# A change to a kernel

A Trainium2 kernel in raw Bass. Each change is traced through the code before it is run; then its result is given, and at the end why.

## The inputs

From the reference program:

~~~python
D_MODEL = 1024
BATCH = 1
SEQ = 256
DEPTH = 2
CHUNK = 64
N_MIXERS = 2
N_SSM_LAYERS = (DEPTH + N_MIXERS - 1) // N_MIXERS
N_ATTN_LAYERS = DEPTH // N_MIXERS
SSM_GROUP = 16
SSM_GROUPS = D_MODEL // SSM_GROUP
SSM_STATE = 64
DT_MIN = 1e-3
DT_MAX = 1e-1
DIFF_HEAD_DIM = 64
DIFF_HEADS = D_MODEL // (2 * DIFF_HEAD_DIM)
V_HEAD_DIM = 2 * DIFF_HEAD_DIM
ROPE_THETA = 10000.0
Q_BLOCK = 128
N_EXPERT_GROUPS = 4
EXPERTS_PER_GROUP = 8
TOP_K = 2
D_EXPERT = D_MODEL // 4
EPS = 1e-6
kernel_name = "hybrid_s5_diffattn_hiermoe_stream"
_drawn_inputs = setup_inputs
def setup_inputs(seed: int = 0) -> dict:
    key = jax.random.key(seed)
    ks = jax.random.split(key, 32)
    f32 = jnp.float32
    def nrm(k, shape, scale):
        return jax.random.normal(k, shape, f32) * scale
    NA, NB, L = N_SSM_LAYERS, N_ATTN_LAYERS, DEPTH
    G, P, HG = SSM_GROUPS, SSM_STATE, SSM_GROUP
    NG, NE, F = N_EXPERT_GROUPS, EXPERTS_PER_GROUP, D_EXPERT
    D = D_MODEL
    n_idx = jnp.arange(P, dtype=f32)
    return {
        'x': nrm(ks[0], (BATCH, SEQ, D), 1.0),
        'norm_mix_g': 1.0 + nrm(ks[1], (L, D), 0.02),
        'norm_ffn_g': 1.0 + nrm(ks[2], (L, D), 0.02),
        'final_norm_g': 1.0 + nrm(ks[3], (D,), 0.02),
        'ssm_w_in': nrm(ks[4], (NA, D, D), D ** -0.5),
        'ssm_lam_re': -0.5 + nrm(ks[5], (NA, G, P), 0.01),
        'ssm_lam_im': math.pi * n_idx + nrm(ks[6], (NA, G, P), 0.01),
        'ssm_log_dt': jax.random.uniform(ks[7], (NA, G), f32, math.log(DT_MIN), math.log(DT_MAX)),
        'ssm_b_re': nrm(ks[8], (NA, G, P, HG), (0.5 / HG) ** 0.5),
        'ssm_b_im': nrm(ks[9], (NA, G, P, HG), (0.5 / HG) ** 0.5),
        'ssm_c_re': nrm(ks[10], (NA, G, HG, P), (0.5 / P) ** 0.5),
        'ssm_c_im': nrm(ks[11], (NA, G, HG, P), (0.5 / P) ** 0.5),
        'ssm_d': nrm(ks[12], (NA, D), 1.0),
        'ssm_w_glu': nrm(ks[13], (NA, D, 2 * D), D ** -0.5),
        'attn_w_qkv': nrm(ks[14], (NB, D, 3 * D), D ** -0.5),
        'attn_lambda_q1': nrm(ks[15], (NB, DIFF_HEAD_DIM), 0.1),
        'attn_lambda_k1': nrm(ks[16], (NB, DIFF_HEAD_DIM), 0.1),
        'attn_lambda_q2': nrm(ks[17], (NB, DIFF_HEAD_DIM), 0.1),
        'attn_lambda_k2': nrm(ks[18], (NB, DIFF_HEAD_DIM), 0.1),
        'attn_subln_g': 1.0 + nrm(ks[19], (NB, V_HEAD_DIM), 0.02),
        'attn_w_o': nrm(ks[20], (NB, D, D), D ** -0.5),
        'moe_w_router_group': nrm(ks[21], (L, D, NG), D ** -0.5),
        'moe_b_router_group': nrm(ks[22], (L, NG), 0.01),
        'moe_w_router_expert': nrm(ks[23], (L, D, NG, NE), D ** -0.5),
        'moe_b_router_expert': nrm(ks[24], (L, NG, NE), 0.01),
        'moe_w_gate': nrm(ks[25], (L, NG, NE, D, F), D ** -0.5),
        'moe_w_up': nrm(ks[26], (L, NG, NE, D, F), D ** -0.5),
        'moe_w_down': nrm(ks[27], (L, NG, NE, F, D), F ** -0.5),
    }
def setup_inputs(seed=0):
    import zlib
    import numpy as np
    out = dict(_drawn_inputs(seed))
    spreads = {}
    factors = {'final_norm_g': 3.013, 'ssm_lam_re': 8.0, 'attn_subln_g': 3.108}
    for name, (base, spread) in spreads.items():
        noise = np.random.default_rng([zlib.crc32(name.encode()), seed]).standard_normal(out[name].shape)
        drawn = base * np.exp(spread * noise) if base else spread * noise
        out[name] = __import__('jax').numpy.asarray(drawn.astype(out[name].dtype))
    for name, factor in factors.items():
        out[name] = (out[name] * factor).astype(out[name].dtype)
    return out
~~~

## The kernel

This version passes the check below. Parts that the changes do not touch are left out, as marked.

~~~python
import math
from contextlib import ExitStack
import numpy as np
import concourse.bass as bass
from concourse import mybir
F32 = mybir.dt.float32
I32 = mybir.dt.int32
BF16 = mybir.dt.bfloat16
ALU = mybir.AluOpType
ACT = mybir.ActivationFunctionType
AX = mybir.AxisListType
P = 128
# ... lines 13 to 15 left out
KD = D // P
EPS = 1e-6
SB = 4
M = T // SB
PAIRS = 32
PC = 32
OCT = 8
SEG = 8
# ... lines 24 to 52 left out
C_HALF = C_TURN + 1
# ... lines 54 to 58 left out
        at = next(n for n, (s, _) in enumerate(order) if not (s == LATE and i in dense) and not (s == SPLIT and i >= 6 * NQ) and not (s == SPLIT1 and i <= 6 * NQ + 16))
# ... lines 60 to 94 left out
def build(nc, a, out):
    with ExitStack() as ctx:
# ... lines 97 to 99 left out
        def sem(name):
            return ctx.enter_context(nc.semaphore(name))
# ... lines 102 to 115 left out
        before = con[:, C_BEFORE:C_ONES].bitcast(BF16)
# ... lines 117 to 120 left out
        Fw = part(0, 4096).rearrange("p (r c) -> p r c", r=PAIRS)
        W2 = part(4096, 8192).rearrange("p (i r c) -> p i r c", i=2, r=PAIRS)
        X = part(12288, 64 * M).rearrange("p (i l r h) -> p i l r h", i=2, l=SEG, r=PAIRS)
# ... lines 124 to 136 left out
        U4 = gains[:].rearrange("p a n -> p (a n)").rearrange("p (r m) -> p r m", r=PAIRS)
        gT = part(0, 2048).rearrange("p (c t) -> p c t", c=KD)
        bb1 = xr[:, 1, :, :].rearrange("p k q -> p (k q)")
        BB = [v.rearrange("p (r c) -> p r c", r=PAIRS) for v in (bb0, bb1)]
        pre = ring[:, 3:6, :].rearrange("p u n -> p (u n)")
        first_of, second_of = pre[:, 0:4096], ring[:, 2, :]
        W1 = [v.rearrange("p (i t j c) -> p i t j c", i=2, t=4, j=SB)
              for v in (first_of[:, 0:1024], second_of[:, 0:1024], first_of[:, 0:1024], second_of[:, 1024:2048])]
        Ps = first_of[:, 1024:1408].rearrange("p (i j r) -> p i j r", i=3, j=4)
        W1T = [v[:, 2048:4096].rearrange("p (i r c) -> p i r c", i=2, r=OCT) for v in (first_of, second_of)]
        Bn = pre[:, 4096:5120].rearrange("p (i r c) -> p i r c", i=2, r=PAIRS)
        mu = pre[:, 11264:12032].rearrange("p (i n r) -> p i n r", i=3, n=SEG)
        Bb = pre[:, 5120:6144].rearrange("p (i r c) -> p i r c", i=2, r=PAIRS)
        Cn = pre[:, 6144:7168].rearrange("p (i c s) -> p i c s", i=2, c=KD)
        Cc = pre[:, 7168:8192].rearrange("p (i r c) -> p i r c", i=2, r=PAIRS)
        Cb = pre[:, 8192:10240].rearrange("p (i r c) -> p i r c", i=2, r=PAIRS)
        Xs = [pre[:, 6144 + 1024 * n:7168 + 1024 * n].rearrange("p (i r m) -> p i r m", i=2, r=OCT) for n in range(PAIRS // OCT)]
# ... lines 154 to 162 left out
        V_AT = (2, 0, 0, 2)
        dense = part(0, 4096).rearrange("p (n r s c) -> p n r s c", n=8, r=OCT, s=SB)
# ... lines 165 to 227 left out
        at = part(9216, 512)
# ... lines 229 to 239 left out
        s_d = sem("d_in")
        s_con, s_x, s_lam, s_bc, s_router, s_gain0, s_gains, s_gain, s_att = (
            sem(n) for n in ("con_in", "x_in", "lam_in", "bc_in", "router_in", "gain0_in", "gains_in", "gain_in", "att_in"))
        landed = [sem(f"landed{u}") for u in range(SLOTN)]
        out_done = sem("out_done")
        dstep, pstep = sem("dve_steps"), sem("pool_steps")
        squares, var_ready, root_ready, normed = (sem(n) for n in ("squares", "var_ready", "root_ready", "normed"))
        hT_psum, hT_ready, hT_late = sem("hT_psum"), sem("hT_ready"), sem("hT_late")
        g_psum, g_kept = sem("g_psum"), sem("g_kept")
        h_back, p0_ready, p1_ready, r1_done, r2_done = (sem(n) for n in ("h_back", "p0_ready", "p1_ready", "r1_done", "r2_done"))
        mixed = sem("mixed")
        dt_ready, er_ready, arg_ready, sin_ready = (sem(n) for n in ("dt_ready", "er_ready", "arg_ready", "sin_ready"))
        lam_ready, lam_psum, c_psum, c_ready = (sem(n) for n in ("lam_ready", "lam_psum", "c_psum", "c_ready"))
        cleared, half_clear, rest_clear, warm = sem("cleared"), sem("half_clear"), sem("rest_clear"), sem("warm")
        u_done = sem("u_done")
        w1_ready, w1_first, w2_ready, w1_turned, w1T_ready = (
            sem(n) for n in ("w1_ready", "w1_first", "w2_ready", "w1_turned", "w1T_ready"))
        part_ready = sem("part_ready")
# ... lines 258 to 265 stand in the diff
        state = sem("state")
        y_done, gelu_ready, g_turned, g_ready = (sem(n) for n in ("y_done", "gelu_ready", "g_turned", "g_ready"))
        glu_done, sig_ready, glu_prod = sem("glu_done"), sem("sig_ready"), sem("glu_prod")
        logits_done, gate_sub, gate_exp, mask_ready, pos_done, cum_ready = (
            sem(n) for n in ("logits_done", "gate_sub", "gate_exp", "mask_ready", "pos_done", "cum_ready"))
        sel_ready, scw_ready, gathered, xg_low, xg_high = (
            sem(n) for n in ("sel_ready", "scw_ready", "gathered", "xg_low", "xg_high"))
        gate_done, gu_done, sil_ready, hid_ready, turned = (
            sem(n) for n in ("gate_done", "gu_done", "sil_ready", "hid_ready", "turned"))
        down_done, y0_ready, y1_ready, scat0, scat1 = (
            sem(n) for n in ("down_done", "y0_ready", "y1_ready", "scat0", "scat1"))
        back_ready, x_new, x_free = sem("back_ready"), sem("x_new"), sem("x_free")
        w_kept, hi_ready, rest_ready, mid_ready, split_ready = (
            sem(n) for n in ("w_kept", "hi_ready", "rest_ready", "mid_ready", "split_ready"))
        x_late, rope_ready = sem("x_late"), sem("rope_ready")
        qkv_done, qkv_kept, v_kept, qk_turned, qkT_ready = (
            sem(n) for n in ("qkv_done", "qkv_kept", "v_kept", "qk_turned", "qkT_ready"))
        lam_sum, lam_exp = sem("lam_sum"), sem("lam_exp")
        scores_done, peak_ready, exp_ready, att_ready, att_turned, attT_ready, av_done = (
            sem(n) for n in ("scores_done", "peak_ready", "exp_ready", "att_ready", "att_turned", "attT_ready", "av_done"))
        osq, ovar, oroot, o_ready, o_turned, oT_ready, wo_done = (
            sem(n) for n in ("osq", "ovar", "oroot", "o_ready", "o_turned", "oT_ready", "wo_done"))
        final_ready = sem("final_ready")
# ... lines 289 to 316 left out
        passing = [nc.dram_tensor(f"passing{b}", (P, 512), F32).ap() for b in range(4)]
        staged = [pre[:, 10752:11264], pre[:, 4096:4608], pre[:, 4608:5120], pre[:, 4096:4608]]
        def inputs_kept(copy, o, b):
            src = ps[:, V_AT[o] + b, :].rearrange("p (r i l h) -> p i l r h", r=4, i=2, l=SEG)
            pr = slice(OCT * o + 4 * b, OCT * o + 4 * b + 4)
            for i in range(2):
                copy(X[:, i, 0, pr, 1:SEG], src[:, i, SEG - 1, :, 0:SEG - 1])
                ins = copy(X[:, i, 1:SEG, pr, :], src[:, i, 0:SEG - 1, :, :])
# ... lines 325 to 327 left out
        def _(sp):
# ... lines 329 to 331 left out
            def columns(i, w, c0, kp):
                u = i if i < UNITS else slot_of(i)
                src = w.rearrange("(p k) n -> p k n" if kp else "(k p) n -> p k n", k=KD)
                sp.dma_start(win[u], src[:, :, c0:c0 + 512]).then_inc(landed[u], 16)
# ... lines 336 to 345 left out
            def whole(l, q, j):
# ... lines 347 to 351 left out
                src = w[e0:e0 + 2, :].rearrange("e (p n) -> p e n", p=P)
                if slot_of(i) in (SPLIT, SPLIT1):
                    for e in range(2):
                        sp.dma_start(halves[slot_of(i)][e], src[:, e, :]).then_inc(here, 16)
                else:
                    sp.dma_start(places[slot_of(i)].rearrange("p (e n) -> p e n", e=2), src).then_inc(here, 16)
            def glu(half, c):
                u = GLU_AT[half][c]
                src = a["ssm_w_glu"][0].rearrange("(k p) n -> p k n", k=KD)
                c0 = 1024 * half + 512 * c
                sp.dma_start(win[u], src[:, :, c0:c0 + 512]).then_inc(landed[u], 16)
            def restack(b):
# ... lines 364 to 373 stand in the diff
            restack(2)
            restack(3)
            glu(1, 0)
            sp.wait_ge(v_done, 8)
            sp.wait_ge(d_ready, 8)
            glu(0, 1)
            glu(1, 1)
            for l in range(2):
                sp.dma_start(ffg[:, l, :], a["norm_ffn_g"][l].rearrange("(k q) -> q k", k=KD)).then_inc(s_router, 16)
                sp.dma_start(wr[:, l, :, 0:NG], a["moe_w_router_group"][l].rearrange("(k p) n -> p k n", k=KD)).then_inc(s_router, 16)
# ... lines 384 to 388 left out
            sp.wait_ge(y_done, 4)
# ... lines 390 to 450 left out
        def _(pool):
            def pool_link(ins, n):
                ins.then_inc(pstep, 1)
                pool.wait_ge(pstep, n)
            def clear(v, pieces):
                n = v.shape[1] // pieces
                for k in range(pieces):
                    ins = pool.memset(v[:, n * k:n * k + n], 0.0)
                ins.then_inc(cleared, 1)
            clear(pre[:, 8192:10240], 2)
            clear(bb0, 1)
# ... lines 462 to 469 stand in the diff
                pw = lambda i: spread(Ps[:, i, :, pr].rearrange("p j r -> p r j"), 3, 16)
                cc = lambda i: spread(Cc[:, i, pr, :], 2, SB)
                for i in range(2):
                    n = 2 * o + i
                    pool.tensor_tensor(v4(t3), pw(0 if i == 0 else 2), cc(0), ALU.mult).then_inc(pstep, 1)
                    pool_link(pool.tensor_tensor(v4(t4), pw(1 if i == 0 else 0), cc(1), ALU.mult), 2 * n + 2)
                    pool.tensor_tensor(dense[:, n], v4(t3), v4(t4), ALU.subtract).then_inc(d_ready, 1)
                    pool.wait_ge(d_ready, n + 1)
            for half in range(2):
# ... lines 479 to 481 left out
        def _(act):
            def dma(dst, src, s):
                act.dma_start(dst, src).then_inc(s, 16)
            for g in range(2):
                at = slice(16 * g, 16 * g + 16)
# ... lines 487 to 492 left out
            def square(tt, src):
                act.activation(xr[:, tt, :, :].rearrange("p k q -> p (k q)"), src, ACT.Square,
                               accum_out=small[:, 8 + tt:9 + tt]).then_inc(squares, 1)
            def keep_turned(i, banks):
                for b in range(2):
                    if i == 0:
                        act.wait_ge(hT_psum, b + 1)
                    for k in (2 * b, 2 * b + 1):
                        ins = act.activation(hT[:, k, :], ps[:, banks + b, 256 * (k % 2):256 * (k % 2) + 256], ACT.Copy,
                                             scale=gq[:, i, k:k + 1])
# ... lines 503 to 509 left out
            def norm_raw(first):
                act.wait_ge(scat1, first)
                for tt in range(TT):
                    act.copy(x[:, tt, 512:1024], ps[:, 2 * tt + 1, :]).then_inc(x_late, 1)
# ... lines 514 to 528 left out
            def keep_tile(i, tt):
# ... lines 530 to 533 left out
                for k in range(4):
                    ins = act.activation(hT[:, k, tt * P:(tt + 1) * P], ps[:, TURN_AT[i][tt], P * k:P * k + P], ACT.Copy,
                                         scale=gain[:, k:k + 1])
# ... lines 537 to 549 left out
            act.copy(gq[:, 0, :], ps[:, 7, 0:KD]).then_inc(g_kept, 1)
            act.wait_ge(g_kept, 1)
            keep_turned(0, 0)
            act.wait_ge(arg_ready, 1)
            act.activation(lam[:, 5, :], lam[:, 5, :], ACT.Sin).then_inc(sin_ready, 1)
            act.activation(lam[:, 6, :], lam[:, 6, :], ACT.Sin).then_inc(sin_ready, 1)
            for n in range(4):
                ins = act.activation(part(8192 + 1024 * n, 1024), con[:, 0:1024], ACT.Copy, scale=0.0)
            ins.then_inc(rest_clear, 1)
            def keep_u(b):
                act.wait_ge(u_done, 2 * b + 2)
                if b == 3:
# ... lines 562 to 575 stand in the diff
                    for g in range(2):
                        for h in range(2):
                            dst = BB[i][64 * g:64 * g + 64, :, 16 * g:16 * g + 16].rearrange("p (t h) c -> p t h c", h=2)
                            src = Bb[64 * h:64 * h + 64, i, :, :].rearrange("p (t x) c -> p t x c", x=2)
                            act.copy(dst[:, :, h, :], src[:, :, g, :]).then_inc(block_b, 1)
            def swap_powers():
                act.wait_ge(pow_ready, 1)
                for g in range(2):
                    for h in range(2):
                        dst = Ps[64 * g:64 * g + 64, 0:2, :, :].rearrange("p i j (t h) -> p i j t h", h=2)
                        src = Pw[64 * h:64 * h + 64, 0:2, 1:5, :].rearrange("p i j (t x) -> p i j t x", x=2)
                        act.copy(dst[:, :, :, :, h], src[:, :, :, :, g]).then_inc(swapped_ready, 1)
                act.wait_ge(swapped_ready, 4)
                act.activation(Ps[:, 2, :, :], Ps[:, 1, :, :], ACT.Copy, scale=-1.0).then_inc(swapped_ready, 1)
                act.copy(mu[:, 0:2, 0, :], Ps[:, 0:2, 3, :]).then_inc(mu_first, 1)
            def multipliers(to, values):
                act.copy(to[:, 0:4:3], spread(values(0), 1, 2))
                act.copy(to[:, 2], values(1))
                act.activation(to[:, 1], values(1), ACT.Copy, scale=-1.0).then_inc(mu4_ready, 1)
            def keep_mu4():
                flat = mu4_flat.rearrange("p (n q r) -> p q n r", n=2, q=4)
                multipliers(flat, lambda i: mu[:, i, 0:SEG:SEG - 1, :])
                act.activation(mu[:, 2, :, :], mu[:, 1, :, :], ACT.Copy, scale=-1.0).then_inc(mu4_ready, 1)
            act.wait_ge(c_psum, 1)
            for i in range(2):
                act.copy(Cc[:, i, :, :].rearrange("p r c -> p (r c)"), ps[:, 4 + i, :]).then_inc(c_ready, 1)
            swap_powers()
            keep_u(0)
            def first(o):
# ... lines 605 to 608 left out
                for i in range(2):
                    act.copy(W1[o][:, i, :, 0, :], Bb[:, i, OCT * o:OCT * o + OCT, :].rearrange("p (t x) c -> p t (x c)", x=2)).then_inc(w1_first, 1)
            def keep_w1T(o, i):
# ... lines 612 to 614 left out
                src = ps[:, 4 + i, :].rearrange("p (r c) -> p r c", c=64)
                for g in range(2):
                    act.activation(W1T[o % 2][:, i, :, 64 * g:64 * g + 64], src, ACT.Copy,
                                   scale=con[:, C_HALF + g:C_HALF + g + 1]).then_inc(w1T_ready, 1)
            def keep_x(o, bs):
                for b in bs:
                    act.wait_ge(v_done, 2 * o + b + 1)
                    inputs_kept(act.copy, o, b).then_inc(v_in, 1)
            def own(half, js=range(SB)):
                act.wait_ge(k_ready, half + 1)
                act.wait_ge(cleared, 4 + half)
                for j in js:
                    for r in range(4):
                        kps = ps[32 * r:32 * r + 32, 6 + half, :].rearrange("p (q n) -> p q n", q=KD // 2)
                        dst = Fw[32 * j:32 * j + 32, 16 * half:16 * half + 16, :].rearrange("p (q a) n -> p q a n", a=4)
                        act.copy(dst[:, :, r, 32 * (3 - j):P], kps[:, :, 0:32 * (j + 1)]).then_inc(f_ready, 1)
            def spread_w2(n):
# ... lines 632 to 635 left out
                for g in range(2):
                    h = slice(64 * g, 64 * g + 64)
                    dst = W2[h, i, OCT * o:OCT * o + OCT, :].rearrange("p r (s c) -> p r s c", s=SB)[:, :, :, 16 * g:16 * g + 16]
                    ins = act.copy(dst, dense[h, n])
# ... lines 640 to 647 left out
            keep_w1T(1, 0)
            first(2)
            first(3)
            keep_x(0, (0, 1))
            keep_w1T(1, 1)
            spread_w2(1)
            keep_x(1, (0,))
            act.wait_ge(mu_ready, 1)
            act.wait_ge(v_in, 3)
            multipliers(ps[:, 0, 0:64].rearrange("p (q r) -> p q r", q=4), lambda i: mu[:, i, 0, 0:16])
# ... lines 658 to 676 stand in the diff
            def gelu(o):
                act.wait_ge(y_done, o + 1)
                if o >= 2:
                    act.wait_ge(g_turned, o - 1)
                act.activation(act_y[:, o % 2, :, :].rearrange("p s (r c) -> p r s c", r=4),
                               ps[:, o, :].rearrange("p (r s c) -> p r s c", r=4, s=SB), ACT.Gelu_apprx_tanh).then_inc(gelu_ready, 1)
            def keep_g(o):
                act.wait_ge(g_turned, o + 1)
                for c in range(2):
                    ins = act.copy(gT[:, 2 * o + c, :].rearrange("p (h l s) -> p s l h", h=SEG, s=SB),
                                   ps[:, o, :].rearrange("p (s c l h) -> p c s l h", s=SB, c=2, l=SEG)[:, c])
# ... lines 688 to 694 left out
            own(1)
# ... lines 696 to 716 left out
            def moe(l):
                act.activation(small[:, 40:41], small[:, 41:42], ACT.Exp)
                banks = [(tt, b) for tt in range(TT) for b in range(2)]
                def keep_part(i, done, counter, n):
                    tt, b = banks[n]
                    act.wait_ge(done, 4 * l + n + 1)
                    act.copy(parts[i][:, tt, :, 64 * b:64 * b + 64],
# ... lines 724 to 736 left out
                def keep_gathered():
                    for k in range(4, KD):
                        ins = act.activation(xg[:, k, :], ps[:, 5, P * (k - 4):P * (k - 4) + P], ACT.Copy,
                                             scale=gq[:, 2 * l + 1, k:k + 1])
# ... lines 741 to 744 left out
                for q in range(NQ):
# ... lines 746 to 748 left out
                    with act.Fori(0, passes) as p:
# ... lines 750 to 755 left out
                        if l == 0:
                            act.wait_ge(scat1, n + 1)
                            act.copy(turned_both, ps[:, 7, :]).then_inc(back_ready, 1)
                        else:
                            act.copy(hidT, ps[:, 7, 0:256]).then_inc(back_ready, 1)
                        act.wait_ge(gathered, 2 * n + 2 * l + 4)
                        keep_gathered()
                        if l == 0:
                            act.wait_ge(down_done, 2 * n + 3)
                            act.copy(yy[:, 512:1024], ps[:, 7, :]).then_inc(y1_ready, 1)
                        else:
                            m = m0 + p
                            act.wait_ge(y0_ready, n + 1)
                            act.copy(y_hi[:, 0:512], yy[:, 0:512]).then_inc(hi_ready, 1)
                            act.wait_ge(w_kept, m + 1)
                            act.wait_ge(down_done, 2 * n + 3)
                            act.activation(yy[:, 512:1024], ps[:, 7, :], ACT.Copy, scale=wcol).then_inc(y1_ready, 1)
                            act.wait_ge(y1_ready, n + 1)
                            act.copy(y_hi[:, 512:1024], yy[:, 512:1024]).then_inc(hi_ready, 1)
                            for half in range(2):
                                act.wait_ge(rest_ready, 2 * m + half + 1)
                                act.copy(y_mid[:, 512 * half:512 * half + 512], yy[:, 512 * half:512 * half + 512]).then_inc(mid_ready, 1)
# ... lines 778 to 785 left out
            def keep_v(tt, cs):
                act.wait_ge(rope_ready, tt + 1)
                for c in cs:
                    act.wait_ge(qkv_done, 6 * tt + c + 1)
                    act.activation(vv[:, tt, 512 * c - 2048:512 * c - 1536], ps[:, qkv_bank(tt, c), :], ACT.Copy,
                                   scale=small[:, 14 + tt:15 + tt]).then_inc(v_kept, 1)
            def keep_qk(tt, c):
                act.wait_ge(qk_turned, 4 * tt + c + 1)
                act.copy(qk[:, 4 * c:4 * c + 4, tt * P:(tt + 1) * P],
                         ps[:, (6 if tt == 0 else 2) + c % 2, :].rearrange("p (h t) -> p h t", h=4)).then_inc(qkT_ready, 1)
            def soft(g):
# ... lines 797 to 802 left out
                for j in range(2):
                    for h in range(heads):
                        n = heads * j + h
                        act.activation(Pb[:, g % 2, j, keys * h:keys * h + keys], ps[:, sbank + j, keys * h:keys * h + keys],
                                       ACT.Exp, bias=row[:, 8 + n:9 + n], scale=DH ** -0.5,
                                       accum_out=row[:, 16 + n:17 + n]).then_inc(exp_ready, 1)
            def keep_att(g):
# ... lines 810 to 812 left out
                act.copy(atT[:, g % 2, :], ps[:, groups[g][4], :]).then_inc(attT_ready, 1)
            def keep_o(g):
                act.wait_ge(av_done, g + 1)
                if g < 2:
                    dst = osb[0][:, 512 * g:512 * g + 512]
                else:
                    dst = osb[1][:, 256 * (g - 2):256 * (g - 2) + 256]
                act.copy(dst, ps[:, groups[g][5], 0:512 if g < 2 else 256]).then_inc(osq, 1)
# ... lines 821 to 824 left out
            def keep_oT(n):
                act.wait_ge(o_turned, n + 1)
                if n < 2:
                    dst, src = oT[:, 4 * n:4 * n + 4, 0:P], ps[:, 5 - n, :]
                else:
                    dst, src = oT[:, 2 * n - 4:2 * n - 2, P:2 * P], ps[:, 4, 0:2 * P]
                act.copy(dst, src.rearrange("p (h t) -> p h t", t=P)).then_inc(oT_ready, 1)
# ... lines 832 to 877 left out
        def _(dve):
# ... lines 879 to 970 left out
            def cmul(dst, n, v, w):
# ... lines 972 to 976 left out
                TTo(dst(0), s[0], s[1], ALU.subtract)
                link(TTo(dst(1), s[2], s[3], ALU.add))
# ... lines 979 to 1008 left out
            v5 = lambda v: v[:, 0:OCT * 48].rearrange("p (t j x c) -> p t j x c", t=4, j=3, x=2)
            def weights(o):
                pw = lambda i: spread(powers_ps[:, i, 4 * o:4 * o + 4], 4, 16)
                bb = lambda i: spread(of(Bb[:, i, OCT * o:OCT * o + OCT, :]), 2, 3)
# ... lines 1013 to 1022 left out
            dve.wait_ge(mu_first, 1)
# ... lines 1024 to 1026 left out
            dve.sem_inc(mu_ready, 1)
            weights(2)
            weights(3)
            def advance(dst, src, by, n=None, table=scan4):
                o = src.shape[2:]
# ... lines 1032 to 1034 left out
                link(TTo(both, spread(src, 1, 2), by if n is None else spread(by, 4, SEG), ALU.mult))
                cut = (lambda i: both[:, :, i, :]) if n is None else (lambda i: both[:, :, i, :, 0:n])
                link(TTo(dst, dst, cut(0), ALU.add))
                link(TTo(dst, dst, cut(1), ALU.add))
            def skips(half):
                dve.wait_ge(k_done, 2 * half + 2)
                taps = ps[:, 6 + half, :].rearrange("p (q n) -> p q n", q=KD // 2)[:, :, 0:PC]
                TTo(taps, taps, skip[:, 4 * half:4 * half + 4, :], ALU.add).then_inc(k_ready, 1)
            def local_states(half):
                rs = slice(16 * half, 16 * half + 16)
                dve.wait_ge(v_in, 8 if half else 4)
                dve.wait_ge(mu4_ready, 3 if half else 1)
                for l in range(1, SEG):
                    n = SEG if l < SEG - 1 else SEG - 1
                    dst = X[:, :, l + 1, rs, :] if l < SEG - 1 else X[:, :, 0, rs, 1:SEG]
                    if half == 0:
                        advance(dst, X[:, :, l, rs, :], mu4_ps, n, scan_ps)
                    else:
                        advance(dst, X[:, :, l, rs, :], mu4[:, :, :, 0, rs], n)
                if half == 0:
                    dve.sem_inc(local_done, 1)
            def carries(half):
# ... lines 1057 to 1064 stand in the diff
                flat = hT[:].rearrange("p k t -> p (k t)")
                n = 2 * OCT * SEG * (SEG - 1)
                tmp = [flat[:, n * k:n * k + n].rearrange("p (i l r h) -> p i l r h", i=2, l=SEG - 1, r=OCT) for k in range(2)]
                by = lambda i: spread(mu[:, i, 0:SEG - 1, pr], 3, SEG)
                start = lambda i: spread(X[:, i, 0, pr, :], 1, SEG - 1)
                for i in range(2):
                    TTo(tmp[0][:, i], start(i), by(0), ALU.mult)
                    ins = TTo(tmp[1][:, i], start(1 - i), by(1 if i else 2), ALU.mult)
                link(ins)
                dst = X[:, :, 1:SEG, pr, :].rearrange("p i l r h -> p i l (r h)")
                if o == 1:
                    dve.wait_ge(d_ready, 8)
                if o == 2:
                    dve.wait_ge(k_done, 4)
                for i in range(2):
                    dve.tensor_copy(Xs[o][:, i, :, 0:SEG], X[:, i, 0, pr, :])
                link(TTo(dst, dst, tmp[0].rearrange("p i l r h -> p i l (r h)"), ALU.add))
                for i in range(2):
                    ins = TTo(Xs[o][:, i, :, SEG:64].rearrange("p r (l h) -> p l r h", h=SEG), X[:, i, 1:SEG, pr, :], tmp[1][:, i], ALU.add)
                link(ins)
                dve.sem_inc(state, 1)
            for half in range(2):
# ... lines 1087 to 1093 stand in the diff
                    dve.wait_ge(u_done, 8)
                carried(2 * half)
                carried(2 * half + 1)
            def gated(turn_no):
                n = GLU_ORDER[turn_no]
                tt, c = n % 2, n // 2
                dve.wait_ge(sig_ready, turn_no + 1)
                link(TTo(sig[:, 1, :], ps[:, GLU_OUT[n], :], sig[:, 0, :], ALU.mult))
                TTo(x[:, tt, 512 * c:512 * c + 512], x[:, tt, 512 * c:512 * c + 512], sig[:, 1, :], ALU.add).then_inc(mixed, 1)
            dve.wait_ge(s_gains, 48)
# ... lines 1104 to 1111 left out
            def first_best(dst, v, n, best, tmp, least):
# ... lines 1113 to 1116 left out
                link(TTo(dst, tmp, spread(least, 2, n), ALU.is_equal))
            def moe(l):
# ... lines 1119 to 1176 left out
                select(slice(0, QE), slice(C_SLOT, C_SLOT + SLOTS))
# ... lines 1178 to 1207 left out
                weigh(slice(0, QE), base + 2 * l)
# ... lines 1209 to 1291 left out
            def rotate(tt, c):
# ... lines 1293 to 1300 left out
                src = ps[:, c if tt == 0 else c % 2, :].rearrange("p (h n) -> p h n", h=8)
                ra, rc = (v.rearrange("p (h n) -> p h n", h=8) for v in (rope1, rope2))
                TTo(ra, src, spread(cs, 1, 8), ALU.mult).then_inc(dstep, 1)
                TTo(rc[:, :, 0:32], src[:, :, 32:64], spread(sn[:, 0:32], 1, 8), ALU.mult).then_inc(dstep, 1)
                count[0] += 2
                link(TTo(rc[:, :, 32:64], src[:, :, 0:32], spread(sn[:, 32:64], 1, 8), ALU.mult))
# ... lines 1307 to 1318 left out
            def combine(g):
# ... lines 1320 to 1327 left out
                for h in range(heads):
                    k = slice(keys * h, keys * h + keys)
                    ins = TS(at[:, k], Pb[:, g % 2, 1, k], row[:, 32 + h:33 + h], None, ALU.mult)
                link(ins)
                for h in range(heads):
                    k = slice(keys * h, keys * h + keys)
                    ins = STT(at[:, k], Pb[:, g % 2, 0, k], row[:, 24 + h:25 + h], at[:, k], ALU.mult, ALU.add)
                ins.then_inc(att_ready, 1)
            def spread_o(n):
                if n == 0:
                    return osb[0].rearrange("p (h e) -> p h e", h=H), slice(0, 8), 2
                return (osb[1][:, 256 * (n - 1):256 * n].rearrange("p (h e) -> p h e", h=2), slice(6 + 2 * n, 8 + 2 * n), n + 2)
# ... lines 1340 to 1404 left out
        def _(pe):
            mm = pe.matmul
            def turn():
                pe.wait_ge(normed, 2)
                for b in range(4):
                    for k in (2 * b, 2 * b + 1):
                        for tt in range(TT):
                            ins = mm(ps[:, b, 256 * (k % 2) + P * tt:256 * (k % 2) + P * tt + P], x[:, tt, P * k:P * k + P],
# ... lines 1413 to 1426 left out
            def normed_rows(l, tt, b):
                pe.wait_ge(normed, 2 * l + 3 + tt)
                mm(ps[:, BACK[tt][b], :].rearrange("p (k q) -> p q k", k=KD), scales[:, tt, :],
                   x[:, tt, 512 * b:512 * b + 512].rearrange("p (q k) -> p q k", k=KD),
                   start=True, stop=False, skip_group_check=True).then_inc(h_back, 1)
            def logits(l, tt):
# ... lines 1433 to 1436 left out
                for k in range(KD):
                    ins = mm(ps[:, 5, 36 * tt:36 * tt + 36], hT[:, k, tt * P:(tt + 1) * P], wr[:, l, k, :],
# ... lines 1439 to 1447 left out
            def inputs(c, ks=range(KD)):
                if c % 4 == 0 and ks[0] == 0:
                    pe.wait_ge(landed[c // 4], 16)
                if c == 4 and ks[0] == 0:
                    pe.wait_ge(v_in, 1)
                if c == 6:
                    pe.wait_ge(v_in, 2)
                for k in ks:
                    if c == 0 and k % 2 == 0:
                        pe.wait_ge(hT_ready if k < 4 else hT_late, k // 2 % 2 + 1)
                    ins = mm(ps[:, c // 2, 256 * (c % 2):256 * (c % 2) + 256], win[c // 4][:, k, P * (c % 4):P * (c % 4) + P],
# ... lines 1459 to 1461 left out
            def turn_params():
# ... lines 1463 to 1469 left out
                for i in range(2):
                    for q in range(KD):
                        for g in range(2):
                            ins = mm(ps[64 * g:64 * g + 64, 4 + i, 64 * q:64 * q + 64], Cn[:, i, q, :], idg[:, :, g, :],
                                     start=True, stop=True)
                ins.then_inc(c_psum, 1)
            def turn_w1(o, i):
                n = 2 * o + i
                pe.wait_ge(w1_ready, n + 1)
                pe.wait_ge(w1_first, n + 1)
                if n == 0:
                    pe.wait_ge(c_ready, 2)
                if o:
                    pe.wait_ge(w1T_ready, 4 * o - 2 + 2 * i)
# ... lines 1484 to 1489 stand in the diff
                if o == 1:
                    pe.wait_ge(u_staged, 4)
                if o == 2:
                    pe.wait_ge(v_in, 4)
                    pe.wait_ge(local_done, 1)
# ... lines 1495 to 1508 stand in the diff
                        for i in range(2):
                            for r in range(4):
                                pair = OCT * o + 4 * quad + r
                                at0 = P * (pair // 4 % 4)
                                ins = mm(ps[32 * r:32 * r + 32, 6 + pair // 16, at0 + lo:at0 + hi], BB[i][:, pair, :], tap[:, i, pair, 0:hi - lo],
                                         start=(i == 0), stop=(i == 1))
                ins.then_inc(k_done, 1)
            inputs(0)
            turn_params()
# ... lines 1518 to 1521 left out
            turn_w1(0, 1)
            inputs(3, range(4, KD))
            turn_w1(1, 0)
            drive(0)
            turn_w1(1, 1)
            inputs(4, range(4))
            drive(1)
            inputs(4, range(4, KD))
            inputs(5)
# ... lines 1531 to 1559 stand in the diff
                    ins = pe.transpose(ps[:, o, P * i:P * i + P], act_y[:, o % 2, i, :], ident)
                ins.then_inc(g_turned, 1)
            def glu(n, ks):
                tt, c = n % 2, n // 2
                for k in ks:
                    if k % 2 == 0:
                        pe.wait_ge(g_ready, k // 2 + 1)
                    for half in range(2):
                        u = GLU_AT[half][c]
                        if k == 0:
                            pe.wait_ge(landed[u], 16 * DENSE[u])
                        ins = mm(ps[:, GLU_OUT[n] + half, :], gT[:, k, tt * P:(tt + 1) * P], win[u][:, k, :],
# ... lines 1572 to 1579 stand in the diff
            glu(0, range(2))
            turn_g(1)
            glu(0, range(2, 4))
            taps(2)
            taps(3)
            glu(2, range(4))
            pe.wait_ge(f_ready, 32)
            glu(1, range(2))
            y_taps(2)
            y_states(2)
            glu(1, range(2, 4))
            turn_g(2)
            y_taps(3)
            y_states(3)
# ... lines 1594 to 1598 left out
            def residual(l, tt, half):
                pe.wait_ge(mixed, 4 * l + 2 + 2 * tt)
                return mm(ps[:, 2 * tt + half, :], ident, x[:, tt, 512 * half:512 * half + 512], start=True, stop=True)
            def moe(l):
# ... lines 1603 to 1605 left out
                def less(i, ready, done, n):
                    tt, b = banks[n]
                    pe.wait_ge(ready, 4 * l + n + 1)
                    mm(ps[:, BACK[tt][b], :].rearrange("p (k q) -> p k q", k=KD), minus, parts[i][:, tt, :, 64 * b:64 * b + 64],
                       start=False, stop=(i == 1), skip_group_check=True).then_inc(done, 1)
# ... lines 1611 to 1621 left out
                mm(ps[:, 5, 128:160], before, msk[:, 0, :], start=True, stop=True)
                mm(ps[:, 5, 160:192], before, msk[:, 1, :], start=True, stop=False)
                mm(ps[:, 5, 160:192], ones, msk[:, 0, :], start=False, stop=True)
                mm(ps[:, 5, 192:224], ones, msk[:, 0, :], start=True, stop=False)
                mm(ps[:, 5, 192:224], ones, msk[:, 1, :], start=False, stop=True).then_inc(pos_done, 1)
                pe.wait_ge(part_ready, 4 * l + 2)
                residual(l, 1, 1).then_inc(x_free, 1)
                def gather(ks):
                    for k in ks:
                        for tt in range(TT):
                            for i in range(3):
                                ins = mm(ps[:, 4 + k // 4, P * (k % 4):P * (k % 4) + P], parts[i][:, tt, k, :], sel[:, tt, :],
# ... lines 1634 to 1641 left out
                def project_pair(q, j, done, late=None):
                    slots = wait_landed(q, j)
                    for k in range(KD):
                        if k == 4 and late is not None:
                            pe.wait_ge(xg_high, late)
                        for e in range(QE):
                            s = slice(32 * e, 32 * e + 32)
                            ins = mm(ps[s, 6 + j // 2, 0:256], xg[:, k, s], pairs[slots[e // 2]][e % 2][:, k, :],
# ... lines 1650 to 1659 left out
                def scatter_parts(m):
                    pe.wait_ge(split_ready, 2 * m + 2)
                    for tt, scat in enumerate((scat0, scat1)):
                        for half in range(2):
                            for i, v in enumerate((y_hi, y_mid, None)):
                                ins = mm(ps[:, 2 * tt + half, :], selT[:, P * tt:P * tt + P], low_half(half) if i == 2 else v[:, 512 * half:512 * half + 512],
                                         start=False, stop=(i == 2), skip_group_check=True)
# ... lines 1667 to 1671 left out
                for q in range(NQ):
# ... lines 1673 to 1675 left out
                    with pe.Fori(0, passes) as p:
# ... lines 1677 to 1694 left out
                        for half in range(2):
                            for k in range(2):
                                for e in range(QE):
                                    s = slice(32 * e, 32 * e + 32)
                                    ins = mm(ps[s, 6 + half, :], hidT[:, P * k + 32 * e:P * k + 32 * e + 32],
# ... lines 1700 to 1702 left out
                        if l == 0:
                            for half, (y_here, scat) in enumerate(((y0_ready, scat0), (y1_ready, scat1))):
                                pe.wait_ge(y_here, n + 1)
                                for tt in range(TT):
                                    ins = mm(ps[:, 2 * tt + half, :], swT[:, P * tt:P * tt + P],
                                             yy[:, 512 * half:512 * half + 512], start=False, stop=True, skip_group_check=True)
# ... lines 1709 to 1721 left out
            def project(tt, c):
# ... lines 1723 to 1731 left out
                for k in range(KD):
                    ins = mm(ps[:, qkv_bank(tt, c), :], hT[:, k, tt * P:(tt + 1) * P], win[slot][:, k, :],
# ... lines 1734 to 1743 left out
            def scores(g):
# ... lines 1745 to 1749 left out
                for h in range(heads):
                    for j in range(2):
                        s = slice(64 * j, 64 * j + 64)
                        ins = mm(ps[:, sbank + j, keys * h:keys * h + keys], qk[s, h0 + h, b * P:(b + 1) * P],
# ... lines 1754 to 1762 left out
            def values(g):
# ... lines 1764 to 1770 left out
                for h in range(heads):
                    for k in range(b + 1):
                        n = (b + 1) * h + k
                        ins = mm(ps[:, obank, col + P * h:col + P * h + P], atT[:, g % 2, P * n:P * n + P],
                                 vv[:, k, P * (h0 + h):P * (h0 + h) + P], start=(k == 0), stop=(k == b))
                ins.then_inc(av_done, 1)
            def turn_o(n):
                pe.wait_ge(o_ready, max(n, 1))
                src = osb[0][:, 512 * n:512 * n + 512] if n < 2 else osb[1][:, 256 * (n - 2):256 * (n - 2) + 256]
                for h in range(src.shape[1] // P):
                    ins = pe.transpose(ps[:, 5 if n == 0 else 4, P * h:P * h + P], src[:, P * h:P * h + P], ident)
                ins.then_inc(o_turned, 1)
            def out_proj(c, bank, ks=range(KD)):
# ... lines 1784 to 1786 left out
                for k in ks:
                    ins = mm(ps[:, bank, :], oT[:, k, 0:P], win[slot][:, k, :], start=(k == 0), stop=(k == KD - 1))
                if ks[-1] == KD - 1:
                    ins.then_inc(wo_done, 1)
            def out_add(g, cs=(0, 1)):
# ... lines 1792 to 1794 left out
                for c in cs:
                    for k in (h0, h0 + 1):
                        ins = mm(ps[:, 2 + c, :], oT[:, k, P:2 * P], win[slot_of(unit(0, NQ, 6 + c))][:, k, :],
# ... lines 1798 to 1885 left out
~~~

## The check

Each version is built for the chip and then run in the instruction-level simulator with its race detector on. The run must end, and the outputs must be finite and agree with the reference within bounds. A version can fail by a data race, a semaphore race, a deadlock, NaN or inf, wrong values, a read of memory that it has not written, or a refusal by the build. The simulator fills memory that was never written with NaN and refuses most reads of bytes that still belong to an earlier tile.

## Change 1, to the kernel above

~~~diff
--- before.py
+++ after.py
@@ -258,8 +258,8 @@
         k_done, k_ready, f_ready, v_done = (sem(n) for n in ("k_done", "k_ready", "f_ready", "v_done"))
         v_in = sem("v_in")
         bbar_ready, block_b, pow_ready = sem("bbar_ready"), sem("block_b"), sem("pow_ready")
-        swapped_ready, mu_first, mu_ready, mu4_ready, local_done = (
-            sem(n) for n in ("swapped_ready", "mu_first", "mu_ready", "mu4_ready", "local_done"))
+        swapped_ready, mu_first, mu_ready, mu4_ready, local_done, signed_ready = (
+            sem(n) for n in ("swapped_ready", "mu_first", "mu_ready", "mu4_ready", "local_done", "signed_ready"))
         d_ready, u_staged = sem("d_ready"), sem("u_staged")
         u_out = [sem(f"u_out{b}") for b in range(4)]
         u_in = [sem(f"u_in{b}") for b in range(4)]
@@ -364,10 +364,10 @@
                 sp.wait_ge(u_staged, 2 * b + 2)
                 sp.dma_start(passing[b], staged[b]).then_inc(u_out[b], 16)
                 sp.wait_ge(u_out[b], 16)
-                rows = passing[b].rearrange("(q c) (k s m) -> c k q s m", q=4, k=2, s=SB)
+                rows = passing[b].rearrange("(q c) (s n) -> c q s n", q=4, s=SB)
                 for j in range(SB):
-                    dst = U4[32 * j:32 * j + 32, OCT * b:OCT * b + OCT, :].rearrange("c (k q) m -> c k q m", k=2)
-                    sp.dma_start(dst, rows[:, :, :, SB - 1 - j, :]).then_inc(u_in[b], 16)
+                    dst = U4[32 * j:32 * j + 32, OCT * b:OCT * b + OCT, :].rearrange("c (q k) m -> c q (k m)", k=2)
+                    sp.dma_start(dst, rows[:, :, SB - 1 - j, :]).then_inc(u_in[b], 16)
             restack(0)
             restack(1)
             glu(0, 0)
@@ -462,8 +462,15 @@
             pool.wait_ge(hT_psum, 1)
             clear(bb1, 1)
             pool.wait_ge(rest_clear, 1)
+            pool.wait_ge(c_ready, 2)
+            pool.wait_ge(cleared, 3)
+            for i in range(2):
+                for g in range(2):
+                    h = slice(64 * g, 64 * g + 64)
+                    pool.tensor_scalar(Cb[h, i, :, 16 * g:16 * g + 16], Cc[h, i, :, :], -1.0 if i else 1.0, None,
+                                       ALU.mult).then_inc(signed_ready, 1)
+                    pool.wait_ge(signed_ready, 2 * i + g + 1)
             pool.wait_ge(swapped_ready, 5)
-            pool.wait_ge(c_ready, 2)
             v4 = lambda v: v.rearrange("p (r j c) -> p r j c", r=OCT, j=SB)
             for o in range(PAIRS // OCT):
                 pr = slice(OCT * o, OCT * o + OCT)
@@ -562,14 +569,8 @@
                     act.wait_ge(u_out[1], 16)
                 for c in range(2):
                     src = ps[:, b, 256 * c:256 * c + 256].rearrange("p (h l s) -> p s l h", l=SEG, s=SB)
-                    act.copy(staged[b][:, 256 * c:256 * c + 256].rearrange("p (s l h) -> p s l h", s=SB, l=SEG), src).then_inc(u_staged, 1)
-            def signed_c():
-                act.wait_ge(cleared, 1)
-                for i in range(2):
-                    for g in range(2):
-                        h = slice(64 * g, 64 * g + 64)
-                        act.activation(Cb[h, i, :, 16 * g:16 * g + 16], Cc[h, i, :, :],
-                                       ACT.Copy, scale=(-1.0 if i else 1.0)).then_inc(c_ready, 1)
+                    dst = staged[b].rearrange("p (s k l h) -> p k s l h", s=SB, k=2, l=SEG)[:, c]
+                    act.copy(dst, src).then_inc(u_staged, 1)
             def blocks_b():
                 act.wait_ge(cleared, 3)
                 for i in range(2):
@@ -658,19 +659,17 @@
             keep_x(1, (1,))
             keep_mu4()
             spread_w2(2)
-            signed_c()
-            blocks_b()
             spread_w2(3)
             keep_u(2)
+            blocks_b()
             keep_w1T(2, 0)
             keep_w1T(2, 1)
-            own(0, (0, 1))
             keep_u(3)
             keep_w1T(3, 0)
             keep_w1T(3, 1)
-            own(0, (2,))
+            own(0, (0, 1))
             keep_x(2, (0, 1))
-            own(0, (3,))
+            own(0, (2, 3))
             keep_x(3, (0, 1))
             spread_w2(4)
             spread_w2(5)
@@ -1057,8 +1056,8 @@
                 rs = slice(16 * half, 16 * half + 16)
                 at = lambda h: X[:, :, 0, rs, h]
                 for h in range(1, SEG - 1):
-                    if half and h == 4:
-                        skips(1)
+                    if h == 4:
+                        skips(half)
                     advance(at(h + 1), at(h), mu4[:, :, :, 1, rs])
             def carried(o):
                 pr = slice(OCT * o, OCT * o + OCT)
@@ -1087,7 +1086,6 @@
                 local_states(half)
                 if half == 0:
                     link(TTo(skip, spread(con[:, C_SKIP:C_SKIP + PC], 1, KD), spread(dcol, 2, PC), ALU.mult))
-                    skips(0)
                     dve.wait_ge(mu4_ready, 3)
                 carries(half)
                 if half == 0:
@@ -1484,6 +1482,8 @@
                 for t in range(4):
                     ins = pe.transpose(ps[:, 4 + i, P * t:P * t + P], W1[o][:, i, t, :, :].rearrange("p j c -> p (j c)"), ident)
                 ins.then_inc(w1_turned, 1)
+            def inputs_of(o, r):
+                return U4[:, OCT * o + 2 * (r % 4) + r // 4, :]
             def drive(o):
                 pe.wait_ge(w1T_ready, 4 * o + 4)
                 pe.wait_ge(u_in[o], 16 * SB)
@@ -1495,14 +1495,14 @@
                 for r in range(OCT):
                     for i in range(2):
                         ins = mm(ps[:, V_AT[o] + r // 4, P * (r % 4) + 64 * i:P * (r % 4) + 64 * i + 64], W1T[o % 2][:, i, r, :],
-                                 U4[:, OCT * o + r, :], start=True, stop=True)
+                                 inputs_of(o, r), start=True, stop=True)
                     if r % 4 == 3:
                         ins.then_inc(v_done, 1)
             def taps(o):
                 pe.wait_ge(w2_ready, o + 1)
                 if o == 0:
                     pe.wait_ge(block_b, 8)
-                    pe.wait_ge(c_ready, 6)
+                    pe.wait_ge(signed_ready, 4)
                     pe.wait_ge(w1_ready, 8)
                 for quad in range(2):
                     for lo, hi, tap in ((0, PC, Cb), (PC, P, W2)):
@@ -1531,29 +1531,33 @@
             turn_w1(2, 0)
             turn_w1(2, 1)
             inputs(6)
-            taps(0)
-            taps(1)
             inputs(7)
             turn_w1(3, 0)
             turn_w1(3, 1)
+            taps(0)
+            taps(1)
             drive(2)
             drive(3)
             across = [4 * (n % 2) + n // 2 for n in range(OCT)]
             def rows(o, r):
                 h = r // 4
                 return ps[64 * h:64 * h + 64, o, P * (r % 4):P * (r % 4) + P]
-            def y_taps(o):
+            def y_taps(o, begin=True):
                 pe.wait_ge(f_ready, 16 if o < 2 else 32)
                 pe.wait_ge(v_in, 6 if o < 2 else 8)
                 for r in across:
-                    mm(rows(o, r), U4[:, OCT * o + r, :], Fw[:, OCT * o + r, :], start=(r % 4 == 0), stop=False, skip_group_check=True)
-            def y_states(o):
+                    ins = mm(rows(o, r), inputs_of(o, r), Fw[:, OCT * o + r, :], start=(begin and r % 4 == 0), stop=not begin, skip_group_check=True)
+                if not begin:
+                    ins.then_inc(y_done, 1)
+            def y_states(o, begin=False):
+                pe.wait_ge(v_in, 6 if o < 2 else 8)
                 pe.wait_ge(state, o + 1)
                 for i in range(2):
                     for r in across:
-                        ins = mm(rows(o, r), Xs[o][:, i, r, :], W2[:, i, OCT * o + r, :], start=False, stop=(i == 1),
-                                 skip_group_check=True)
-                ins.then_inc(y_done, 1)
+                        ins = mm(rows(o, r), Xs[o][:, i, r, :], W2[:, i, OCT * o + r, :], start=(begin and i == 0 and r % 4 == 0),
+                                 stop=(i == 1 and not begin), skip_group_check=True)
+                if not begin:
+                    ins.then_inc(y_done, 1)
             def turn_g(o):
                 pe.wait_ge(gelu_ready, o + 1)
                 for i in range(SB):
@@ -1572,8 +1576,8 @@
                                  start=(k == 0), stop=(k == KD - 1))
                 if k == KD - 1:
                     ins.then_inc(glu_done, 1)
-            y_taps(0)
-            y_states(0)
+            y_states(0, True)
+            y_taps(0, False)
             y_taps(1)
             turn_g(0)
             y_states(1)
~~~

### Trace

1. Hunks in order.
- Semaphores: `signed_ready` is added.
- `restack`: the DRAM view and the U4 destination change from (k q) pair order to (q k).
- Pool: it writes Cb from Cc before the dense products, with the wait for `c_ready` 2 moved ahead and new waits for `cleared` 3 and `signed_ready`.
- `keep_u`: the staged layout changes from (k s l h) to (s k l h). ACT's `signed_c` is removed.
- ACT order: `blocks_b` goes after `keep_u(2)`, and `own(0, ...)` goes after `keep_w1T(3, 1)`.
- DVE: `skips(0)` moves into `carries(0)` at h == 4.
- PE: `inputs_of` is new, and the `taps` wait becomes `signed_ready` 4. `taps(0)`/`taps(1)` move after `turn_w1(3, 1)`. In bank 0 the states now open the accumulation and the taps close it.

2. Staged layout. Does every element reach its place? ACT's source is `(h l s) -> p s l h`, shape 4x8x8. The destination is the [:, c] slice of `p k s l h`, also 4x8x8, at offset 128s + 64c + 8l + h. c = 0, s = 0 fills 0..63; c = 1, s = 0 fills 64..127; c = 1, s = 3 fills 448..511. The 512 columns are covered once. The two increments per b still meet `u_staged` 2b + 2.

3. Restack. `(q c) (s n)` with s = 4 gives n = 128 = (k, m). For j = 0 the source is s = 3, columns 384..511; for j = 3 it is s = 0. Source shape is 32x4x128. The destination `c (q k) m -> c q (k m)` is also 32x4x128, and k and m merge because pair rows of 64 are adjacent. Partitions stay in dim 0. Pair slot 2q + k holds partition block q and half k, where the old slot was 4k + q. Four DMAs still give 64 = `16 * SB`.

4. Readers of U4. `inputs_of(o, r)` is 8o + 2(r % 4) + r // 4. r = 0 gives 0, r = 4 gives 1, r = 5 gives 3, r = 7 gives 7. With r = 4k + q this is 2q + k, which matches step 3. Both printed readers, `drive` and `y_taps`, go through it, while Fw, W1T and X keep index r. The permutation closes.

5. Cb on Pool. Output `Cb[h, i, :, 16g:16g+16]` and input `Cc[h, i, :, :]` are both 64x32x16 fp32 in SBUF, legal for Pool, starting at partition 0 or 64. Cc is written by ACT with `c_ready` reaching 2, and Pool waits for 2. Cb is zeroed by Pool's own `clear`, counted in `cleared`, and Pool waits for 3: pre, bb0 and bb1 are exactly the three increments before it. The core-to-core hazard between Pool instructions, of which the Trainium skill's "GPSIMD Engine Reference" warns, is closed by that wait. The factor is -1.0 for i = 1, as before.

6. Who overwrites Cc or Cb? Xs[1] is pre 7168..8192, which is Cc. `carried(1)` waits for `d_ready` 8, incremented by Pool after the signed copies, each of which Pool itself waited for. Xs[2] and Xs[3] are Cb; `carried(2)` waits for `k_done` 4, after all `taps`. The removed ACT copies carried `c_ready` 3 to 6, whose only printed waiter was `taps`, now `signed_ready` 4. That count is 2 x 2 = 4.

7. Does Pool's new work make a cycle? It needs `c_ready` 2, which ACT gives before `swap_powers()` and thus before the `swapped_ready` 5 Pool already waited for. No.

8. Moved `taps`. PE now runs inputs(6), inputs(7), `turn_w1(3, 0)` and (3, 1), then `taps(0)`. `turn_w1(3, 0)` needs `w1T_ready` 10, given by `keep_w1T(2, 0)`; (3, 1) needs 12, given by `keep_w1T(2, 1)`. ACT reaches those after `keep_u(2)` (`u_done` 6, from inputs(5)) and `blocks_b` (`cleared` 3). `keep_u(3)` needs `u_done` 8, and inputs(7) is issued before `turn_w1(3, 0)`. `taps(0)` then needs `block_b` 8, `signed_ready` 4, `w1_ready` 8 and w2, all from work not waiting on taps. Lines inside `spread_w2` and `keep_w1T` are left out; their inputs come from earlier Pool and PE work.

9. Moved `skips(0)`. Could DVE, PE and ACT wait in a ring? DVE finishes `local_states(0)` and raises `local_done`, then runs `carries(0)` up to h = 4 and waits for `k_done` 2. PE supplies that without `k_ready` or `state`. DVE adds to bank 6 and raises `k_ready` 1. ACT's `own(0, (0, 1))` waits for it, having already issued `keep_w1T(3, 1)`, which `drive(3)` needs. `drive(2)` needs `v_in` 4 and `local_done` 1, both earlier. `keep_x(2)` gets `v_done` 5 and 6 afterwards. The order is acyclic. `skip` is written under `link` beforehand, and it already had to survive all of `carries(0)` for `skips(1)`.

10. For half 1, `skips(1)` still waits for `k_done` 4. `taps(2)` and `taps(3)` follow `turn_g(1)`, which rests on `state` 2, incremented by `carried(1)` before half 1 begins. No ring.

11. Bank 0 in `y_states(0, True)`. The first writes no longer wait for `f_ready` 16. Who else may touch bank 0? `drive(2)` wrote banks 0 and 1 from PE; ACT reads them in `keep_x(2, (0, 1))`, whose increments make `v_in` 5 and 6. The added `pe.wait_ge(v_in, 6)` covers this. DVE's scratch is covered by `local_done`. Xs[0] is covered by `state` 1; W2 by the `w2_ready` wait in `taps`.

12. Accumulation flags. `across` is 0, 4, 1, 5, 2, 6, 3, 7. Start is set at i = 0 for r = 0 (partitions 0..63) and r = 4 (64..127), the first write in each pair of quadrants. Under the zero region rule of the Trainium skill's "PSUM — Partial Sum Buffer" page, both clears precede all other columns in their quadrants. At i = 1 start is false. `y_taps(0, False)` adds with start false onto the same 128-column blocks and sets stop. For o = 1, 2, 3 `begin=True` in `y_taps` keeps the old flags.

13. `y_done`. For o = 0 only the taps increment; for the others only the states do, so the total is 4. `gelu(0)` waits for 1, after both parts. Matmuls complete in program order, so the last increment covers both halves.

14. Fw against gT. `keep_g(0)` writes gT over Fw half 0 after `g_turned` 1, and `turn_g(0)` still follows `y_taps(1)`. `glu(0, ...)` also stays behind the `f_ready` 16 wait in `y_taps(0, False)`.

15. SP's late loads. `glu(0, 1)` waits for `v_done` 8 and `d_ready` 8. `taps(0)` and `taps(1)` still precede `drive(2)` and `drive(3)`, and Pool's Cc reads precede `d_ready` 8. For staged[3], `act.wait_ge(u_out[1], 16)` remains.

16. Weighing. No printed count, shape or order breaks. The riskiest new access is the early write of bank 0 by `y_states(0, True)`, closed by `pe.wait_ge(v_in, 6 if o < 2 else 8)`. What remains is in lines left out. The forecast is a pass.

Verdict before the run: it passes the check (chance of passing: 87 in 100).

### Result

The version passed the check. It also gave the right result on a Trainium2 chip.

## Why change 1 passed

A near version failed with a data race:

~~~text
RaceCondition: Serialization hazard (Pool instruction with Q7 core 4 writing SBUF partitions 64-79 then Pool instruction with Q7 core 0 writing SBUF partitions 64-79): the earlier instruction is Pool instruction #8 and engine Pool is only synchronized with Pool instructions through #6 when the current instruction issues; two Q7 cores both reading, or both writing, the same 16 SBUF partitions at the same time can corrupt data and hang the Pool engine (seen on trn2 hardware). Make the Pool engine wait for the earlier instruction's completion before it issues the current one.
Earlier instruction:
[cut]
~~~

From that version to this one:

~~~diff
--- before.py
+++ after.py
@@ -464,5 +464,5 @@
             pool.wait_ge(rest_clear, 1)
             pool.wait_ge(c_ready, 2)
-            pool.wait_ge(cleared, 1)
+            pool.wait_ge(cleared, 3)
             for i in range(2):
                 for g in range(2):
@@ -470,4 +470,5 @@
                     pool.tensor_scalar(Cb[h, i, :, 16 * g:16 * g + 16], Cc[h, i, :, :], -1.0 if i else 1.0, None,
                                        ALU.mult).then_inc(signed_ready, 1)
+                    pool.wait_ge(signed_ready, 2 * i + g + 1)
             pool.wait_ge(swapped_ready, 5)
             v4 = lambda v: v.rearrange("p (r j c) -> p r j c", r=OCT, j=SB)
~~~

The most fragile place is the signed-C work moved to Pool. `clear(...)` runs memsets on all 128 partitions, while the g = 1 `tensor_scalar` starts at partition 64. The message shows core 4 writing partitions 64-79 in the earlier instruction and core 0 in the later one. Counted from each operand's start partition, that fits a memset from 0 followed by a g = 1 copy from 64.

In the near version `pool.wait_ge(cleared, 1)` covered only the first `clear`, which is two memsets. If #6 is its second memset, `bb0` is #7 and `bb1` is #8, so #8 is likely the `bb1` memset; the pair's text is cut. The buffers differ, but the message's rule concerns two cores on the same 16 partitions. Here `pool.wait_ge(cleared, 3)` waits for all three clears.

The added `pool.wait_ge(signed_ready, 2 * i + g + 1)` does the same at the exit: its last trip, value 4, stands between the i = 1, g = 1 copy and the 128-partition products. That second pair was not run on its own.

The rule comes from the message; the GPSIMD page of the Trainium skill supports it in part: consecutive Pool instructions are no barrier between cores.

The trace in hindsight. The forecast was right. Step 5 decided it: it counted "exactly the three increments before it" and closed the core-to-core hazard with the wait for 3. Step 6 noted that Pool waited for each signed copy, but never tested the exit into the 128-partition products, where core 4 would meet core 0's partitions. Step 8 rested partly on left-out lines of `spread_w2` and `keep_w1T`. The pass settles that ordering doubt in the simulator, and the reported right result on the chip supports the new bank 0 order.

To carry over. When Pool work starts at partition 64 beside Pool work starting at 0, map the cores from each start partition and check for a completion wait at both entry and exit, even if the buffers differ.
